# A change to a kernel

A Trainium2 kernel in Tile. Each change is traced through the code before it is run; then its result is given, and at the end why.

## The inputs

From the reference program:

~~~python
D_MODEL = 1024
BATCH = 1
SEQ = 256
DEPTH = 2
GRID_W = 64
CTX_LEN = 256
N_EVEN = (DEPTH + 1) // 2
N_ODD = DEPTH // 2
MIX_WIDTH = D_MODEL
DA_HEADS = 4
DA_DK = 64
DA_DV = 2 * DA_DK
MLA_HEADS = 4
MLA_NOPE = 128
MLA_ROPE = 64
MLA_V = 128
MLA_Q_LORA = 256
MLA_KV_LORA = 128
EV_IN = 3 * DA_HEADS * 2 * DA_DK + MLA_Q_LORA + MLA_KV_LORA + MLA_ROPE
NA_HEADS = 16
NA_DH = 64
NA_KH = 8
NA_KW = 16
D_FF = -(-8 * D_MODEL // (3 * 256)) * 256
ROPE_THETA = 10000.0
Q_BLOCK = 128
EPS = 1e-6
NEG_INF = -1e30
CHUNK = 64
PE_DIM = 256
M_HEADS = 4
M_DK = 256
M_DV = 256
M_QK = M_HEADS * M_DK
M_V = M_HEADS * M_DV
CONV_K = 4
R_HEADS = 4
R_DK = 256
R_DV = 512
R_QK = R_HEADS * R_DK
R_V = R_HEADS * R_DV
ROPE_BASE = 10000.0
D_FF_2 = 4 * D_MODEL
IN_SIZES = (M_QK, M_QK, M_V, M_V, M_HEADS, M_HEADS, R_QK, R_QK, R_V, R_V, D_MODEL, D_MODEL)
N_IN = M_QK * 2 + M_V * 2 + M_HEADS * 2 + R_QK * 2 + R_V * 2 + D_MODEL * 2
F_GATE_OFFSET = M_QK * 2 + M_V * 2 + M_HEADS
def setup_inputs(seed=0):
    out = dict(first_inputs(seed))
    for name, value in second_inputs(seed + 1).items():
        if name != "x":
            out[name + "_2"] = value
    return out
def setup_inputs(seed=0):
    import zlib
    import numpy as np
    out = dict(_drawn_inputs(seed))
    spreads = {}
    factors = {'da_q_g': 5.784,
     'da_k_g': 5.042,
     'da_lq1': 200.0,
     'da_lk1': 3.212,
     'da_lq2': 3.305,
     'mla_q_a_g': 8.0,
     'mla_kv_a_g': 5.48,
     'mla_q_g': 8.0,
     'mla_k_g': 8.0,
     'mla_kr_g': 8.0,
     'na_q_g': 8.0,
     'na_k_g': 8.0,
     'na_rpb': 5.832,
     'conv_b_2': 8.0,
     'm_norm_g_2': 3.234,
     'r_norm_g_2': 3.182,
     'b_ff2_2': 3.392,
     'norm3_g_2': 21.02,
     'b_ff1_2': 3.148}
    for name, (base, spread) in spreads.items():
        noise = np.random.default_rng([zlib.crc32(name.encode()), seed]).standard_normal(out[name].shape)
        drawn = base * np.exp(spread * noise) if base else spread * noise
        out[name] = __import__('jax').numpy.asarray(drawn.astype(out[name].dtype))
    for name, factor in factors.items():
        out[name] = (out[name] * factor).astype(out[name].dtype)
    return out
~~~

## The kernel

This version passes the check below. Parts that the changes do not touch are left out, as marked.

~~~python
import math
import numpy as np
import concourse.bacc as bacc
import concourse.bass as bass
import concourse.tile as tile
from concourse import mybir
from concourse.bass_utils import run_bass_kernel_spmd
F32 = mybir.dt.float32
FR = mybir.dt.float32r
AF = mybir.ActivationFunctionType
OP = mybir.AluOpType
X = mybir.AxisListType.X
PSUM = bass.MemoryType.PSUM
P = 128
D = 1024
EPS = 1e-6
# ... lines 17 to 22 stand in the diff
WIN_AT = {"mq": 0, "mk": 1024, "mv": 2048, "mo": 3072, "rq": 4104, "rk": 5128, "rv": 6152, "rg": 8200, "gm": 10248, "gr": 11272}
COLS = (
    ("mod_b0", 48), ("mod_b1", 48), ("mix_g0", 8), ("mix_g1", 8), ("ffn_g0", 8), ("ffn_g1", 8),
    ("q_a_g", 2), ("kv_a_g", 1), ("mq_g", 1), ("mk_g", 1), ("da_o_g", 1), ("na_q_g", 1), ("na_k_g", 1),
    ("n1g0", 8), ("n1g1", 8), ("n2g0", 8), ("n2g1", 8), ("n3g0", 8), ("n3g1", 8),
    ("b_mq0", 8), ("b_mk0", 8), ("b_rq0", 8), ("b_rk0", 8), ("b_mq1", 8), ("b_mk1", 8), ("b_rq1", 8), ("b_rk1", 8),
    ("cw0", 64), ("cw1", 64), ("cb0", 16), ("cb1", 16), ("mng0", 8), ("mng1", 8), ("rng0", 16), ("rng1", 16),
    ("bf0", 32), ("bf1", 32),
# ... lines 31 to 35 left out
def offsets(spec):
    at, out = 0, {}
    for n, w in spec:
        out[n] = (at, w)
        at += w
    return out, at
COL_AT, NCOL = offsets(COLS)
ROW_AT, NROW = offsets(ROWS)
class Act:
    def __init__(self, net, kt, ntok):
        self.wide = ntok == 512
        n = (kt + 3) // 4
        self.h = [net.slot([P, 4, 512], FR) for _ in range(n)]
        self.l = [net.slot([P, 4, 512], FR) for _ in range(n)] if self.wide else self.h
# ... lines 50 to 64 left out
        return self.h[k // 4][:, k % 4, :self.ntok]
    def mlo(self, k):
        o = 0 if self.wide else 256
        return self.l[k // 4][:, k % 4, o:o + self.ntok]
class Net:
    def __init__(self, tc, a, dbg=None):
        self.tc, self.nc, self.a = tc, tc.nc, a
# ... lines 72 to 77 stand in the diff
        return f"{s}{self.n}"
    def slot(self, shape, dt=F32):
        return self.slots.tile(shape, dt, name=self.uid("a"), tag="a")
    def s2(self, shape=(P, 512), dt=F32):
        return self.scr.tile(list(shape), dt, name=self.uid("s"), tag="s")
    def tiny(self, n, dt=F32):
        return self.tin.tile([P, n], dt, name=self.uid("t"), tag="t" if n <= 16 else f"t{n}")
    def mm(self):
        return self.ps.tile([P, 512], F32, name=self.uid("m"), tag="mm", bufs=4)
    def at(self):
        return self.ps.tile([P, 512], F32, name=self.uid("q"), tag="at", bufs=3)
    def ob(self):
        return self.ps.tile([P, 512], F32, name=self.uid("o"), tag="o", bufs=1)
    def col(self, name, k=None):
        o, w = COL_AT[name]
        return self.pcol[:, o:o + w] if k is None else self.pcol[:, o + k:o + k + 1]
# ... lines 94 to 96 left out
    def chunk(self, src, k0, nk, n):
        nc = self.nc
        raw = self.wp.tile([P, nk, n], F32, name=self.uid("wr"), tag="wr", bufs=4)
        nc.sync.dma_start(raw, src[:, k0:k0 + nk, :])
        hi = self.wp.tile([P, nk, n], FR, name=self.uid("wh"), tag="wh", bufs=5)
        lo = self.wp.tile([P, nk, n], FR, name=self.uid("wl"), tag="wl", bufs=5)
        nc.scalar.copy(hi, raw)
        self.turn += 1
        e = nc.gpsimd if self.turn % self.pool_share == 0 else nc.vector
        e.tensor_tensor(lo, raw, hi.bitcast(F32), op=OP.subtract)
        return hi, lo
    def mm3(self, out, ah, al, bh, bl, first, last):
        nc = self.nc
        nc.tensor.matmul(out, ah, bh, start=first, stop=False)
        nc.tensor.matmul(out, ah, bl, start=False, stop=False)
        nc.tensor.matmul(out, al, bh, start=False, stop=last)
    def gemm(self, src, kt, n, toks, evac, order="k", first=0):
        chunks = [(k, min(2, kt - k)) for k in range(0, kt, 2)]
        chunks = chunks[first // 2:] + chunks[:first // 2]
        outs = [None] * len(toks)
        ws = []
        def run(i, c):
            act, ta, t = toks[i]
            if c == 0:
                outs[i] = self.mm()
            o = outs[i][:, :n]
            (k0, nk), (wh, wl) = chunks[c], ws[c]
            end = c == len(chunks) - 1
            for j in range(nk):
                self.mm3(o, act.hi(k0 + j, ta), act.lo(k0 + j, ta), wh[:, j, :], wl[:, j, :], c == 0 and j == 0, end and j == nk - 1)
            if end:
                evac(t, o)
        if order == "t":
            ws += [self.chunk(src, k0, nk, n) for k0, nk in chunks]
# ... lines 131 to 133 left out
        else:
            for c, (k0, nk) in enumerate(chunks):
                ws.append(self.chunk(src, k0, nk, n))
                for i in range(len(toks)):
                    run(i, c)
    def gemm_t(self, src, kt, act, fs, evac):
        n = act.ntok
        per = 512 // n
        outs = [self.mm() for _ in range(4 // per)]
        for k0 in range(0, kt, 2):
            nk = min(2, kt - k0)
            wh, wl = self.chunk(src, k0, nk, 512)
            for i, f in enumerate(fs):
                o = outs[i // per][:, i % per * n:(i % per + 1) * n]
                c = slice(f * P, (f + 1) * P)
                for j in range(nk):
                    k = k0 + j
                    self.mm3(o, wh[:, j, c], wl[:, j, c], act.mhi(k), act.mlo(k), k == 0 and i % per == 0, k == kt - 1 and i % per == per - 1)
                if k0 + nk == kt and i % per == per - 1:
                    o = outs[i // per]
                    evac(i // per, o if per == 1 else o.rearrange("p (f t) -> p f t", f=2))
    def transpose(self, srcs):
        o = self.at()
        for j, s in enumerate(srcs):
            self.nc.tensor.transpose(o[:, j * P:(j + 1) * P], s, self.ident)
        return o
    def split(self, o, n, act, k, t, scale=None, gains=None):
        nc = self.nc
        src = o[:, :n * P].rearrange("p (j t) -> p j t", t=P)
        h, l = act.hin(k, n, t), act.lon(k, n, t)
        if gains is not None:
            y = self.s2((P, n, P))
            nc.vector.tensor_tensor(y, src, gains[:, :, None].to_broadcast([P, n, P]), op=OP.mult)
            src = y
        if scale is None:
            nc.scalar.copy(h, src)
            self.turn3 = getattr(self, "turn3", 0) + 1
            e = nc.gpsimd if gains is not None and self.turn3 % 2 else nc.vector
            e.tensor_tensor(l, src, h.bitcast(F32), op=OP.subtract)
        else:
            nc.scalar.activation(h, src, AF.Copy, scale=scale)
            nc.vector.scalar_tensor_tensor(l, src, scale, h.bitcast(F32), op0=OP.mult, op1=OP.subtract)
    def rsqrt(self, var, n):
        r = self.tiny(n)
        self.nc.gpsimd.tensor_tensor(r, var, self.mhalf[:, :n], op=OP.pow)
        return r
    def rstd(self, x):
        nc = self.nc
        ss = self.tiny(2)
# ... lines 183 to 188 left out
    def normed(self, x, act, t, a, b=None):
        nc = self.nc
        r = self.rstd(x)
        for j in range(2):
# ... lines 193 to 199 left out
            for i in range(4):
# ... lines 201 to 204 left out
                else:
                    nc.scalar.activation(y[:, c], o[:, c], AF.Identity, scale=a[:, k:k + 1], bias=b[:, k:k + 1])
            y = y.rearrange("p (j t) -> p j t", t=P)
            h = act.hin(4 * j, 4, t)
            nc.scalar.copy(h, y)
            nc.vector.tensor_tensor(act.lon(4 * j, 4, t), y, h.bitcast(F32), op=OP.subtract)
    def raw(self, o):
        r = self.s2()[:, :o.shape[1]]
        self.nc.scalar.copy(r, o)
        return r
    def head_rms(self, o, g, d):
        nc = self.nc
        sq = self.s2()
        nc.scalar.activation(sq[:, :g * d], o, AF.Square)
        ss = self.tiny(g)
        nc.vector.tensor_reduce(ss, sq[:, :g * d].rearrange("p (g d) -> p g d", d=d), axis=X, op=OP.add)
        m = self.tiny(g)
        nc.vector.tensor_scalar(m, ss, 1.0 / d, EPS, op0=OP.mult, op1=OP.add)
        return self.rsqrt(m, g)
    def scaled(self, o, r, g, d):
        y = self.s2()
        self.nc.vector.tensor_tensor(y[:, :g * d].rearrange("p (g d) -> p g d", d=d), o.rearrange("p (g d) -> p g d", d=d),
                                     r[:, :, None].to_broadcast([P, g, d]), op=OP.mult)
        return y
    def rope(self, q, tab, t, g, gain):
# ... lines 230 to 244 left out
        nc.vector.tensor_tensor(yv, yv, zv, op=OP.add)
        return y
    def softmax(self, o, n, scale, sums):
        nc = self.nc
        mx = self.tiny(1)
        nc.vector.tensor_reduce(mx, o[:, :n], axis=X, op=OP.max)
        nm = self.tiny(1)
        self.last = nc.vector.tensor_scalar(nm, mx, -scale, None, op0=OP.mult)
        e = self.s2()
        nc.scalar.activation(e[:, :n], o[:, :n], AF.Exp, scale=scale, bias=nm, accum_out=sums)
        return e
    def pv(self, out, e, n, vs):
        nc = self.nc
        nk = n // P
        o = self.transpose([e[:, i * P:(i + 1) * P] for i in range(nk)])
        pt = self.s2()
        self.turn2 = getattr(self, "turn2", 0) + 1
        if self.turn2 % 2:
            nc.scalar.copy(pt[:, :n], o[:, :n])
        else:
            nc.vector.tensor_copy(pt[:, :n], o[:, :n])
        for i in range(nk):
            nc.tensor.matmul(out, pt[:, i * P:(i + 1) * P], vs[i], start=(i == 0), stop=(i == nk - 1))
    def gates(self, l, idx, conds):
        nc = self.nc
        gt = self.slot([P, 2, D])
        for c in range(conds):
            for j in range(2):
                o = self.at()
# ... lines 274 to 277 left out
                nc.scalar.copy(gt[:, c, j * 512:(j + 1) * 512], o)
        return gt
    def modulation(self, l, k0, k1, conds, pool=(), early=False):
        nc = self.nc
        m, acc = self.mod[l], self.macc
        box = {}
        def step(k):
            if early:
                if k % 2 == 0:
                    box[0] = self.slot([P, 2, D])
                    nc.sync.dma_start(box[0], self.a["mod_w"][l, k:k + 2].rearrange("k p d -> p k d"))
                w = box[0][:, k % 2, :]
            else:
                w = self.kp.tile([P, D], F32, name=self.uid("mw"), tag="mw", bufs=2)
                nc.sync.dma_start(w, self.a["mod_w"][l, k])
            for c in range(conds):
                for j in range(2):
                    s = slice(j * 512, (j + 1) * 512)
                    out = w[:, s] if c == conds - 1 else self.kp.tile([P, 512], F32, name=self.uid("mj"), tag="mj", bufs=2)
# ... lines 297 to 305 stand in the diff
                    nc.vector.tensor_tensor(m[:, c, k0:k1], acc[:, l, 0, c, k0:k1], acc[:, l, 1, c, k0:k1], op=OP.add)
# ... lines 307 to 315 stand in the diff
        self.nc.vector.scalar_tensor_tensor(a, m[:, c, shift * 8 + 8:shift * 8 + 16], 1.0, g, op0=OP.add, op1=OP.mult)
        return a, m[:, c, shift * 8:shift * 8 + 8]
    def add_gated(self, xt, gate):
        def evac(nb):
            def f(t, o):
                x, c = xt(t)
                s = slice(nb * 512, (nb + 1) * 512)
                tmp = self.s2()
                self.nc.vector.tensor_tensor(tmp, o, gate[:, c, s], op=OP.mult)
                self.nc.gpsimd.tensor_tensor(x[:, s], x[:, s], tmp, op=OP.add)
            return f
        return evac
    def run(self):
        tc, nc, a = self.tc, self.nc, self.a
        with tc.tile_pool(name="k", bufs=1) as self.keep, tc.tile_pool(name="w", bufs=1) as self.wp, \
                tc.tile_pool(name="a", bufs=12) as self.slots, tc.tile_pool(name="s", bufs=14) as self.scr, \
                tc.tile_pool(name="t", bufs=24) as self.tin, tc.tile_pool(name="ps", bufs=1, space=PSUM) as self.ps:
            with tc.tile_pool(name="k1", bufs=1) as self.kp:
                self.constants()
                self.first()
            with tc.tile_pool(name="k2", bufs=1, reuse_waits="tile") as self.kp:
                self.second()
    def const(self, name, shape):
        t = (self.keep if name in ("pcol", "ident", "gb") else self.kp).tile(shape, F32, name=name, tag=name)
        self.nc.sync.dma_start(t, self.a[name])
        return t
    def constants(self):
# ... lines 343 to 349 left out
        self.macc = self.kp.tile([P, 2, 2, 2, 48], F32, name="macc")
        self.mod = [self.kp.tile([P, 2, 48], F32, name=f"mod{l}") for l in range(2)]
        self.pcol = self.const("pcol", [P, NCOL])
        for f in self.modulation(0, 0, 16, 2, {(k, 1) for k in range(16) if k % 3}, early=True):
            f()
        self.side = self.modulation(0, 16, 40, 2, {(k, 1) for k in range(16, 40)})
# ... lines 356 to 367 left out
    def first(self):
# ... lines 369 to 371 left out
        for n in ("da_q", "da_k", "ml_q", "ml_k"):
            c = self.kp.tile([P, 2, 64], F32, name="c" + n)
            s = self.kp.tile([P, 2, 64], F32, name="s" + n)
# ... lines 375 to 377 left out
        lam = self.lam()
        aff = [self.affine(0, 0, self.col("mix_g0"), c) for c in range(2)]
        h = Act(self, 8, 512)
        for t in TOK:
            x, c = self.token(t)
            self.normed(x, h, t, *aff[c])
        y = self.even(h, tabs, lam)
# ... lines 385 to 390 stand in the diff
            self.gemm(a["w_out"][0, nb], 8, 512, [(y, t, t) for t in TOK], ev(nb), first=4)
        self.dbg("x_mix0", self.x)
        self.dbg("c_mix0", self.ctx)
        aff = [self.affine(0, 3, self.col("ffn_g0"), c) for c in range(2)]
        h = Act(self, 8, 512)
        for t in TOK:
            x, c = self.token(t)
            self.normed(x, h, t, *aff[c])
        self.side = self.modulation(0, 40, 48, 2) + self.modulation(1, 0, 16, 2) + self.modulation(1, 16, 48, 1)
        self.swiglu(0, h, TOK, [4, 4, 3], 2)
# ... lines 401 to 406 stand in the diff
            x, c = self.token(t)
            self.normed(x, hx if t < 2 else hc, t % 2, *aff[c])
        y = self.odd(hx, hc)
        gate = self.gates(1, 2, 1)
        ev = self.add_gated(self.token, gate)
        for nb in range(2):
            self.gemm(a["w_out"][1, nb], 8, 512, [(y, t, t) for t in range(2)], ev(nb), first=4)
        self.dbg("x_mix1", self.x)
        aff = self.affine(1, 3, self.col("ffn_g1"), 0)
# ... lines 416 to 420 left out
    def lam(self):
        nc = self.nc
        s = self.tiny(2)
        for i, (q, k) in enumerate((("lq1", "lk1"), ("lq2", "lk2"))):
            junk = self.s2()
            nc.vector.scalar_tensor_tensor(junk[:, :64], self.row(q), 1.0, self.row(k), op0=OP.mult, op1=OP.mult,
                                           accum_out=s[:, i:i + 1])
        e = self.tiny(2)
        nc.scalar.activation(e, s, AF.Exp)
        lam = self.kp.tile([P, 1], F32, name="lam")
        nc.vector.scalar_tensor_tensor(lam, e[:, 0:1], 0.8 - 0.6 * math.exp(-0.3 * 0), e[:, 1:2], op0=OP.add, op1=OP.subtract)
        return lam
    def even(self, h, tabs, lam):
        nc, a = self.nc, self.a
        toks = [(h, t, t) for t in TOK]
        dqT, dkT = self.slot([P, 4, 512]), self.slot([P, 4, 512])
        dv = self.slot([P, 4, 512])
        def qk(dst, name):
            def f(t, o):
                o = self.raw(o)
                q = self.scaled(o, self.head_rms(o, 8, 64), 8, 64)
                y = self.rope(q.rearrange("p (g d) -> p g d", d=64), tabs[name], t, 8, self.row(name))
                o2 = self.transpose([y[:, i * P:(i + 1) * P] for i in range(4)])
                nc.scalar.copy(dst[:, :, t * P:(t + 1) * P], o2.rearrange("p (j t) -> p j t", t=P))
            return f
        cT = Act(self, 3, 512)
        rT = self.slot([P, 4, 512])
        def low(t, o):
            ss = self.tiny(3)
# ... lines 450 to 452 left out
            for i, (c0, n) in enumerate(parts):
                nc.scalar.activation(junk[:, c0:c0 + n], o[:, c0:c0 + n], AF.Square, scale=n ** -0.5, accum_out=ss[:, i:i + 1])
            m = self.tiny(3)
            nc.vector.tensor_scalar(m, ss, EPS, None, op0=OP.add)
            r = self.rsqrt(m, 3)
            q = self.s2()
            for i, (c0, n) in enumerate(parts):
# ... lines 460 to 462 left out
            o2 = self.transpose([q[:, 0:P], q[:, P:2 * P], q[:, 2 * P:3 * P], k[:, 0:P]])
            self.split(o2, 3, cT, 0, t, gains=self.pcol[:, COL_AT["q_a_g"][0]:COL_AT["q_a_g"][0] + 3])
            nc.scalar.copy(rT[:, 2, t * P:(t + 1) * P], o2[:, 384:512])
        self.gemm(a["ev1"], 8, 448, toks, low)
        self.gemm(a["ev0"][0], 8, 512, toks, qk(dqT, "da_q"))
        self.gemm(a["ev0"][1], 8, 512, toks, qk(dkT, "da_k"))
        self.gemm(a["ev0"][2], 8, 512, toks, lambda t, o: nc.scalar.copy(dv[:, t, :], o))
        y = Act(self, 8, 512)
        self.diff_attend(y, dqT, dkT, dv, lam)
        qT, kT = self.slot([P, 4, 512]), self.slot([P, 4, 512])
        mv = self.slot([P, 4, 512])
        def uq(b):
            def f(t, o):
                o = self.raw(o)
                q = self.scaled(o, self.head_rms(o, 2, 192), 2, 192)[:, :384].rearrange("p (g d) -> p g d", d=192)
                y = self.rope(q[:, :, 128:192], tabs["ml_q"], t, 2, self.row("ml_q"))
                o2 = self.transpose([q[:, 0, 0:P], q[:, 1, 0:P], y[:, 0:P]])
                nc.scalar.activation(qT[:, 2 * b:2 * b + 2, t * P:(t + 1) * P], o2[:, :256].rearrange("p (j t) -> p j t", t=P),
                                     AF.Copy, scale=self.col("mq_g"))
                nc.vector.tensor_copy(rT[:, b, t * P:(t + 1) * P], o2[:, 256:384])
            return f
        def ukv(b):
            def f(t, o):
                ov = self.raw(o).rearrange("p (g d) -> p g d", d=256)
                sq = self.s2()
                sv = sq[:, :256].rearrange("p (g d) -> p g d", d=P)
                nc.scalar.activation(sv, ov[:, :, 0:P], AF.Square)
                ss, m = self.tiny(2), self.tiny(2)
                nc.vector.tensor_reduce(ss, sv, axis=X, op=OP.add)
                nc.vector.tensor_scalar(m, ss, 1.0 / P, EPS, op0=OP.mult, op1=OP.add)
                r = self.rsqrt(m, 2)
                k = self.s2()
                nc.vector.tensor_tensor(k[:, :256].rearrange("p (g d) -> p g d", d=P), ov[:, :, 0:P],
                                        r[:, :, None].to_broadcast([P, 2, P]), op=OP.mult)
                nc.scalar.copy(mv[:, t, b * 256:(b + 1) * 256].rearrange("p (g d) -> p g d", d=P), ov[:, :, P:256])
                o2 = self.transpose([k[:, 0:P], k[:, P:2 * P]])
                nc.scalar.activation(kT[:, 2 * b:2 * b + 2, t * P:(t + 1) * P], o2[:, :256].rearrange("p (j t) -> p j t", t=P),
                                     AF.Copy, scale=self.col("mk_g"))
            return f
        for b in range(2):
            self.gemm(a["uq"][b], 2, 384, [(cT, t, t) for t in TOK], uq(b))
# ... lines 504 to 559 stand in the diff
        kT = [self.slot([P, 4, 512]) for _ in range(2)]
        vt = [self.slot([P, 4, 512]) for _ in range(2)]
        xt = [(hx, 0, 0), (hx, 1, 1)]
        ct = [(hc, 0, 2), (hc, 1, 3)]
        qg = self.kp.tile([P, 1], F32, name="qg")
        nc.vector.tensor_scalar(qg, self.col("na_q_g"), 64 ** -0.5, None, op0=OP.mult)
        def qk(dst, g):
            def f(t, o):
                o = self.raw(o)
                q = self.scaled(o, self.head_rms(o, 8, 64), 8, 64)
                o2 = self.transpose([q[:, i * P:(i + 1) * P] for i in range(4)])
                nc.scalar.activation(dst[:, :, t * P:(t + 1) * P], o2.rearrange("p (j t) -> p j t", t=P), AF.Copy, scale=g)
            return f
        y = Act(self, 8, 256)
        for b in range(2):
# ... lines 575 to 599 stand in the diff
        n = h.ntok
        b0 = 0
        ev = None
        for nb in parts:
            hid = Act(self, 2 * nb, n)
            for b in range(nb):
                box = {}
                def evac(i, o, b=b, box=box, hid=hid):
                    if (i % 2 if n == 512 else i) == 0:
                        box[0] = self.s2(o.shape)
                        nc.scalar.activation(box[0], o, AF.Silu)
                        return
                    s = box.pop(0)
                    self.last = nc.vector.tensor_tensor(s, s, o, op=OP.mult)
                    hi, lo = (hid.mhi(2 * b + i // 2), hid.mlo(2 * b + i // 2)) if n == 512 else hid.m2(2 * b)
                    nc.scalar.copy(hi, s)
                    e = nc.gpsimd if (b + i // 2) % 2 else nc.vector
                    e.tensor_tensor(lo, s, hi.bitcast(F32), op=OP.subtract)
# ... lines 618 to 623 stand in the diff
                self.gemm(src, 2 * nb, 512, [(hid, t, t) for t in tiles], ev(nb2))
            b0 += nb
    def bias_row(self, l, at, n=512):
        b = self.s2()
        self.nc.sync.dma_start(b[:, :n], self.a["brow"][l:l + 1, at:at + n].to_broadcast([P, n]))
        return b
    def second(self):
        nc, a = self.nc, self.a
        self.onesm = self.kp.tile([P, P], F32, name="onesm")
# ... lines 633 to 651 left out
    def layer(self, l):
# ... lines 653 to 657 left out
        for t in range(2):
            self.normed(x[:, t, :], h, t, self.col(f"n1g{l}"))
        def conv(dst, name, c0):
            def evac(b):
                def f(i, o):
                    acc = self.s2((P, 2, 256))
                    z = self.s2((P, 2, 256))
                    for j in range(2):
                        k = 4 * b + 2 * i + j
                        ch = c0 + k
                        w = lambda q: self.col(f"cw{l}", q * 16 + ch)
                        nc.scalar.activation(z[:, j, :], o[:, j, :], AF.Identity, bias=self.col(f"b_{name}{l}", k))
                        nc.scalar.activation(acc[:, j, :], z[:, j, :], AF.Identity, scale=w(3), bias=self.col(f"cb{l}", ch))
                        for q in (2, 1, 0):
                            s = 3 - q
                            nc.vector.scalar_tensor_tensor(acc[:, j, s:], z[:, j, :256 - s], w(q), acc[:, j, s:], op0=OP.mult, op1=OP.add)
                    nc.scalar.activation(z, acc, AF.Tanh, scale=0.5)
                    k = 4 * b + 2 * i
                    nc.vector.scalar_tensor_tensor(dst[:, k:k + 2, :], z, 1.0, acc, op0=OP.add, op1=OP.mult)
# ... lines 677 to 679 left out
        mv = self.slot([P, 2, D])
        for b in range(2):
            bias = self.bias_row(l, b * 512)
            self.gemm(win("mv", b), 8, 512, xt(h), lambda t, o, b=b, bias=bias: nc.vector.tensor_tensor(
                mv[:, t, b * 512:(b + 1) * 512], o, bias, op=OP.add))
# ... lines 685 to 690 left out
        for hd in range(4):
            o = self.at()
            for k in range(2):
                nc.tensor.matmul(o[:, :256], mk[:, 2 * hd + k, 0:P], mq[:, 2 * hd + k, :], start=(k == 0), stop=(k == 1))
            for k in range(2):
                nc.tensor.matmul(o[:, 256:384], mk[:, 2 * hd + k, P:256], mq[:, 2 * hd + k, P:256], start=(k == 0), stop=(k == 1))
            s = self.s2()
            nc.vector.scalar_tensor_tensor(s[:, :384], o[:, :384], 256 ** -0.5 * 0.25, dt[:, hd, :], op0=OP.mult, op1=OP.mult)
            c = slice(hd * 256, (hd + 1) * 256)
            for t in range(2):
                o = self.at()
                parts = ((0, 0),) if t == 0 else ((P, 0), (256, 1))
                for rhs, dst in ((None, o[:, 256:257]), (mv, o[:, 0:256])):
                    for i, (at, kt) in enumerate(parts):
                        nc.tensor.matmul(dst, s[:, at:at + P], self.onesm[:, 0:1] if rhs is None else rhs[:, kt, c],
                                         start=(i == 0), stop=(i == len(parts) - 1))
                den = self.tiny(1)
                nc.scalar.activation(den, o[:, 256:257], AF.Abs)
                r = self.tiny(1)
                nc.vector.tensor_tensor(r, den, em[:, t * 4 + hd:t * 4 + hd + 1], op=OP.max)
                nc.vector.reciprocal(r, r)
                sc, b = self.layernorm(o[:, 0:256], r)
                nc.scalar.activation(ym[:, t, c], o[:, 0:256], AF.Identity, scale=sc, bias=b)
# ... lines 714 to 733 left out
        def turn(dst, name):
            def evac(b):
                def f(i, o):
                    k = 4 * b + 2 * i
                    z, cz, sz = (self.s2((P, 2, 256)) for _ in range(3))
                    for j in range(2):
                        nc.scalar.activation(z[:, j, :], o[:, j, :], AF.Identity, bias=self.col(f"b_{name}{l}", k + j))
                    nc.vector.tensor_tensor(cz, z, cosb, op=OP.mult)
                    nc.gpsimd.tensor_tensor(sz, z, sinb, op=OP.mult)
                    nc.vector.tensor_tensor(dst[:, k, :], cz[:, 0, :], sz[:, 1, :], op=OP.subtract)
                    nc.vector.tensor_tensor(dst[:, k + 1, :], sz[:, 0, :], cz[:, 1, :], op=OP.add)
                return f
            for b in range(2):
                self.gemm_t(win(name, b), 8, h, range(4), evac(b))
# ... lines 748 to 750 left out
        for b in range(4):
            bias = self.bias_row(l, 2048 + b * 512)
# ... lines 753 to 755 left out
        for hd in range(4):
# ... lines 757 to 775 left out
            bias = self.bias_row(l, 4096 + hd * 512)
            act = yr[hd] = Act(self, 4, 256)
            def rg(t, o, hd=hd, yn=yn, bias=bias, act=act):
# ... lines 779 to 783 left out
                o2 = self.transpose([z[:, i * P:(i + 1) * P] for i in range(4)])
# ... lines 785 to 790 left out
            def f(t, o):
                c = slice(b * 512, (b + 1) * 512)
                nc.vector.scalar_tensor_tensor(gr[:, t, c], gr[:, t, c], 1.0, o, op0=OP.add, op1=OP.mult)
                nc.gpsimd.tensor_tensor(mg[:, t, c], mg[:, t, c], gr[:, t, c], op=OP.add)
# ... lines 795 to 803 left out
            def f(t, o):
                c = slice(b * 512, (b + 1) * 512)
                nc.vector.tensor_tensor(x[:, t, c], x[:, t, c], o, op=OP.add)
# ... lines 807 to 813 left out
        for b in range(2):
            bias = self.s2()
# ... lines 816 to 848 left out
            def f(t, o):
                c = slice(b * 512, (b + 1) * 512)
                th = self.s2()
                nc.scalar.activation(th, o, AF.Tanh, scale=0.5)
                nc.vector.scalar_tensor_tensor(th, th, 1.0, pe[:, t, c], op0=OP.add, op1=OP.mult)
                nc.vector.scalar_tensor_tensor(x[:, t, c], th, 0.5, x[:, t, c], op0=OP.mult, op1=OP.add)
# ... lines 855 to 858 left out
    def tanh_gate(self, dst, l, name, at, h):
        nc = self.nc
        for b in range(2):
            bias = self.bias_row(l, at + b * 512)
            def f(t, o, b=b, bias=bias):
                z = self.s2()
                nc.vector.tensor_tensor(z, o, bias, op=OP.add)
                nc.scalar.activation(dst[:, t, b * 512:(b + 1) * 512], z, AF.Tanh, scale=0.5)
            self.gemm(self.a["win"][l, WIN[name][0] + b], 8, 512, [(h, 0, 0), (h, 1, 1)], f)
    def layernorm(self, o, r):
# ... lines 869 to 871 left out
        mv = self.tiny(2)
# ... lines 873 to 892 left out
        wh, wl = self.s2((P, 8, 8), FR), self.s2((P, 8, 8), FR)
        nc.scalar.copy(wh, raw)
        nc.vector.tensor_tensor(wl, raw, wh.bitcast(F32), op=OP.subtract)
# ... lines 896 to 906 left out
        na, e, d, s, s2, q, mn, lf = (g() for _ in range(8))
# ... lines 908 to 912 left out
        v.tensor_tensor(s2, s, s, op=OP.mult)
# ... lines 914 to 977 left out
def layout(i):
# ... lines 979 to 1015 left out
    rpb = np.where(ok[None], f["na_rpb"][0][:, dr, dc], np.float32(NEG))
# ... lines 1017 to 1036 left out
    pr = {}
# ... lines 1038 to 1040 left out
        pr[n] = f["da_" + n][0]
# ... lines 1042 to 1046 left out
    ar, ac = (t // 64)[:, None] * inv, (t % 64)[:, None] * inv
# ... lines 1048 to 1072 left out
~~~

## The check

Each version is built for the chip and then run in the instruction-level simulator with its race detector on. The run must end, and the outputs must be finite and agree with the reference within bounds. A version can fail by a data race, a semaphore race, a deadlock, NaN or inf, wrong values, a read of memory that it has not written, or a refusal by the build. The simulator fills memory that was never written with NaN and refuses most reads of bytes that still belong to an earlier tile. Tile gives a tile its slot at its first write; tiles of one tag take their slots in the order in which the code first writes them, while other ready work may be reordered; a deadlock over slots is found when the kernel is built. The race detector takes semaphore waits and drains, with what follows from them, as order. Queue order serves between TensorE's matmuls and transposes, except in the row-tile case below; on another engine it does not order a compute instruction's write after an earlier compute instruction's read, whatever the distance. It also counts as data races, when nothing orders them, two engines on one PSUM bank and 32-partition quadrant, reads included; two matmuls from different row tiles of one tiling mode into one bank and quadrant; and two Pool instructions in which different Q7 cores both read or both write the same 16 partitions, the cores being counted from each operand's start partition. A wait on an engine's compute instruction covers its earlier compute instructions. Most reads of SBUF or PSUM bytes last written under another tensor's name are refused, padding included.

## Change 1, to the kernel above

~~~diff
--- before.py
+++ after.py
@@ -17,6 +17,7 @@
 NEG = -1e30
 FT = 22
 TOK = (2, 3, 0, 1)
+ENGINES = {mybir.EngineType.PE, mybir.EngineType.Activation, mybir.EngineType.DVE}
 WIN = {}
 for _n, _b in (("mq", 2), ("mk", 2), ("mv", 2), ("mo", 2), ("rq", 2), ("rk", 2), ("rv", 4), ("rg", 4), ("gm", 2), ("gr", 2)):
     WIN[_n] = (sum(b for _, b in WIN.values()), _b)
@@ -72,6 +73,7 @@
         self.dbg = dbg or (lambda *x: None)
         self.n = 0
         self.turn = 0
+        self.late = [[]]
         self.pool_share = 3
     def uid(self, s):
         self.n += 1
@@ -297,9 +299,13 @@
                     ac = acc[:, l, j, c, k:k + 1]
                     if (k, c) in pool:
                         nc.gpsimd.tensor_tensor(out, w[:, s], self.cb[:, c, s], op=OP.mult)
-                        nc.scalar.activation(out, out, AF.Copy, accum_out=ac)
+                        self.late[-1].append(lambda out=out, ac=ac: nc.scalar.activation(out, out, AF.Copy, accum_out=ac))
                     else:
                         nc.vector.scalar_tensor_tensor(out, w[:, s], 1.0, self.cb[:, c, s], op0=OP.mult, op1=OP.mult, accum_out=ac)
+            self.late[-1].append(lambda: end(k))
+            if early:
+                self.settle()
+        def end(k):
             if k == k1 - 1:
                 o, _ = COL_AT[f"mod_b{l}"]
                 for c in range(conds):
@@ -307,9 +313,18 @@
                     nc.vector.tensor_tensor(m[:, c, k0:k1], m[:, c, k0:k1], self.pcol[:, o + k0:o + k1], op=OP.add)
         return [lambda k=k: step(k) for k in range(k0, k1)]
     def chores(self, ins, n):
+        if len(self.late) > 1:
+            for f in self.late.pop(0):
+                f()
+        self.late.append([])
         with self.tc.issue_after(ins.ins):
             for _ in range(min(n, len(self.side))):
                 self.side.pop(0)()
+    def settle(self):
+        for fs in self.late:
+            for f in fs:
+                f()
+        self.late = [[]]
     def affine(self, l, shift, g, c):
         a = self.tiny(8)
         m = self.mod[l]
@@ -385,6 +400,7 @@
         self.dbg("mod0", self.mod[0])
         self.load_x()
         assert not self.side
+        self.settle()
         gate = self.gates(0, 2, 2)
         ev = self.add_gated(self.token, gate)
         for nb in range(2):
@@ -401,6 +417,7 @@
         self.dbg("x_0", self.x)
         self.dbg("c_0", self.ctx)
         assert not self.side
+        self.settle()
         aff = [self.affine(1, 0, self.col("mix_g1"), c) for c in range(2)]
         hx, hc = Act(self, 8, 256), Act(self, 8, 256)
         for t in TOK:
@@ -504,56 +521,181 @@
         kvA = _Shift(cT, 2)
         for b in range(2):
             self.gemm(a["ukv"][b], 1, 512, [(kvA, t, t) for t in TOK], ukv(b))
+        self.latent_attend(y, qT, kT, rT, mv)
+        return y
+    def attend(self, units, tiles, side=0):
+        nc = self.nc
+        steps = {}
+        def at(step, rank, fn):
+            steps.setdefault(step, []).append((rank, len(steps.get(step, [])), fn))
+        for k, u in enumerate(units):
+            d = {}
+            def score(u=u, d=d):
+                d["o"] = u["score"]()
+            def largest(u=u, d=d):
+                d["nm"] = []
+                for o in d["o"]:
+                    if u.get("bias"):
+                        u["bias"](o)
+                    mx, nm = self.tiny(1), self.tiny(1)
+                    nc.vector.tensor_reduce(mx, o[:, :u["n"]], axis=X, op=OP.max)
+                    self.last = nc.vector.tensor_scalar(nm, mx, -u["scale"], None, op0=OP.mult)
+                    d["nm"].append(nm)
+            def expo(u=u, d=d):
+                d["e"] = []
+                for o, nm, sm in zip(d["o"], d["nm"], u["sums"]):
+                    e = self.s2()
+                    nc.scalar.activation(e[:, :u["n"]], o[:, :u["n"]], AF.Exp, scale=u["scale"], bias=nm, accum_out=sm)
+                    d["e"].append(e)
+            def mix(u=u, d=d):
+                if u.get("mix"):
+                    u["mix"](d["e"])
+                if side:
+                    self.chores(self.last, side)
+            def turn(u=u, d=d):
+                d["pt"] = self.transpose([d["e"][0][:, i * P:(i + 1) * P] for i in range(u["n"] // P)])
+            def move(u=u, d=d, k=k):
+                n = u["n"]
+                pt = self.s2()
+                if k % 2:
+                    nc.scalar.copy(pt[:, :n], d["pt"][:, :n])
+                else:
+                    nc.vector.tensor_copy(pt[:, :n], d["pt"][:, :n])
+                d["pt"] = pt
+            def value(u=u, d=d):
+                out, vs = u["out"](), u["vs"]
+                for i, v in enumerate(vs):
+                    nc.tensor.matmul(out, d["pt"][:, i * P:(i + 1) * P], v, start=(i == 0), stop=(i == len(vs) - 1))
+            at(k, 3, score)
+            at(k, 4, largest)
+            at(k, 7, expo)
+            at(k + 1, 2, mix)
+            at(k + 2, 6, turn)
+            at(k + 3, 1, move)
+            at(k + 3, 5, value)
+            for lag, rank, fn in tiles.get(k, ()):
+                at(k + 3 + lag, rank, fn)
+        with self.tc.manual_schedule(engines=ENGINES):
+            for step in sorted(steps):
+                for _, _, fn in sorted(steps[step], key=lambda x: x[:2]):
+                    fn()
+    def closing(self, box, r, g, d, rms, done):
+        nc = self.nc
+        m = {}
+        def first():
+            m["q"] = self.scaled(box["out"], r(), g, d)
+        def square():
+            m["sq"] = self.s2()
+            nc.scalar.activation(m["sq"], m["q"], AF.Square)
+        def mean():
+            ss, m["m"] = self.tiny(g), self.tiny(g)
+            nc.vector.tensor_reduce(ss, m["sq"].rearrange("p (g d) -> p g d", d=d), axis=X, op=OP.add)
+            nc.vector.tensor_scalar(m["m"], ss, 1.0 / d, EPS, op0=OP.mult, op1=OP.add)
+            m["r"] = self.rsqrt(m["m"], g)
+        def second():
+            m["q"] = self.scaled(m["q"], m["r"], g, d)
+        def turn():
+            m["o"] = self.transpose([m["q"][:, i * P:(i + 1) * P] for i in range(4)])
+        def end():
+            done(m["o"])
+        if not rms:
+            return [(1, 0, first), (2, 8, turn), (3, 0, end)]
+        return [(1, 0, first), (1, 9, square), (2, 0, mean), (3, 0, second), (4, 8, turn), (5, 0, end)]
+    def diff_attend(self, y, dqT, dkT, dv, lam):
+        nc = self.nc
+        og = self.kp.tile([P, 1], F32, name="og")
+        nc.vector.tensor_scalar(og, self.col("da_o_g"), 1.0 - (0.8 - 0.6 * math.exp(-0.3 * 0)), None, op0=OP.mult)
+        units, tiles = [], {}
         for t in TOK:
             k0 = 0 if t < 2 else 256
             n = 512 - k0
             tq = slice(t * P, (t + 1) * P)
-            out = self.ob()
-            sm = self.tiny(4)
+            sm = self.tiny(8)
+            box = {}
             for hd in range(4):
-                o = self.mm()
-                r = slice((hd % 2) * 64, (hd % 2) * 64 + 64)
-                nc.tensor.matmul(o[:, :n], qT[:, hd, tq], kT[:, hd, k0:512], start=True, stop=False)
-                nc.tensor.matmul(o[:, :n], rT[r, hd // 2, tq], rT[r, 2, k0:512], start=False, stop=True)
-                e = self.softmax(o, n, 192 ** -0.5, sm[:, hd:hd + 1])
-                self.chores(self.last, 1)
-                self.pv(out[:, hd * P:(hd + 1) * P], e, n, [mv[:, (k0 // P) + i, hd * P:(hd + 1) * P] for i in range(n // P)])
-            r = self.tiny(4)
-            nc.vector.reciprocal(r, sm)
-            q = self.scaled(out, r, 4, P)
-            o2 = self.transpose([q[:, i * P:(i + 1) * P] for i in range(4)])
-            self.split(o2, 4, y, 4, t)
-        return y
-    def diff_attend(self, y, dqT, dkT, dv, lam):
-        nc = self.nc
-        og = self.kp.tile([P, 1], F32, name="og")
-        nc.vector.tensor_scalar(og, self.col("da_o_g"), 1.0 - (0.8 - 0.6 * math.exp(-0.3 * 0)), None, op0=OP.mult)
+                def score(hd=hd, n=n, tq=tq, k0=k0):
+                    out = []
+                    for i in range(2):
+                        o = self.mm()
+                        r = slice(i * 64, (i + 1) * 64)
+                        nc.tensor.matmul(o[:, :n], dqT[r, hd, tq], dkT[r, hd, k0:512], start=True, stop=True)
+                        out.append(o)
+                    return out
+                def mix(es, hd=hd, n=n, sm=sm):
+                    c = self.tiny(1)
+                    nc.vector.reciprocal(c, sm[:, 4 + hd:5 + hd])
+                    nc.vector.tensor_scalar(c, c, sm[:, hd:hd + 1], lam, op0=OP.mult, op1=OP.mult)
+                    self.last = nc.vector.scalar_tensor_tensor(es[0][:, :n], es[1][:, :n], c, es[0][:, :n], op0=OP.mult, op1=OP.subtract)
+                def out(hd=hd, box=box):
+                    if hd == 0:
+                        box["out"] = self.ob()
+                    return box["out"][:, hd * P:(hd + 1) * P]
+                units.append(dict(score=score, n=n, scale=64 ** -0.5, sums=[sm[:, hd:hd + 1], sm[:, 4 + hd:5 + hd]], mix=mix, out=out,
+                                  vs=[dv[:, (k0 // P) + i, hd * P:(hd + 1) * P] for i in range(n // P)]))
+            def r(sm=sm):
+                r = self.tiny(4)
+                nc.vector.reciprocal(r, sm[:, 0:4])
+                nc.vector.tensor_scalar(r, r, -1.0, None, op0=OP.mult)
+                return r
+            tiles[len(units) - 1] = self.closing(box, r, 4, P, True, lambda o, t=t: self.split(o, 4, y, 0, t, scale=og))
+        self.attend(units, tiles, 1)
+    def latent_attend(self, y, qT, kT, rT, mv):
+        nc = self.nc
+        units, tiles = [], {}
         for t in TOK:
             k0 = 0 if t < 2 else 256
             n = 512 - k0
             tq = slice(t * P, (t + 1) * P)
-            out = self.ob()
+            sm = self.tiny(4)
+            box = {}
+            for hd in range(4):
+                def score(hd=hd, n=n, tq=tq, k0=k0):
+                    o = self.mm()
+                    r = slice((hd % 2) * 64, (hd % 2) * 64 + 64)
+                    nc.tensor.matmul(o[:, :n], qT[:, hd, tq], kT[:, hd, k0:512], start=True, stop=False)
+                    nc.tensor.matmul(o[:, :n], rT[r, hd // 2, tq], rT[r, 2, k0:512], start=False, stop=True)
+                    return [o]
+                def out(hd=hd, box=box):
+                    if hd == 0:
+                        box["out"] = self.ob()
+                    return box["out"][:, hd * P:(hd + 1) * P]
+                units.append(dict(score=score, n=n, scale=192 ** -0.5, sums=[sm[:, hd:hd + 1]], out=out,
+                                  vs=[mv[:, (k0 // P) + i, hd * P:(hd + 1) * P] for i in range(n // P)]))
+            def r(sm=sm):
+                r = self.tiny(4)
+                nc.vector.reciprocal(r, sm)
+                return r
+            tiles[len(units) - 1] = self.closing(box, r, 4, P, False, lambda o, t=t: self.split(o, 4, y, 4, t))
+        self.attend(units, tiles, 1)
+    def near_attend(self, y, b, qT, kT, vt):
+        nc, a = self.nc, self.a
+        units, tiles = [], {}
+        for t in range(2):
             sm = self.tiny(8)
-            for hd in range(4):
-                es = []
-                for i in range(2):
-                    o = self.mm()
-                    r = slice(i * 64, (i + 1) * 64)
-                    nc.tensor.matmul(o[:, :n], dqT[r, hd, tq], dkT[r, hd, k0:512], start=True, stop=True)
-                    es.append(self.softmax(o, n, 64 ** -0.5, sm[:, 4 * i + hd:4 * i + hd + 1]))
-                c = self.tiny(1)
-                nc.vector.reciprocal(c, sm[:, 4 + hd:5 + hd])
-                nc.vector.tensor_scalar(c, c, sm[:, hd:hd + 1], lam, op0=OP.mult, op1=OP.mult)
-                c2 = nc.vector.scalar_tensor_tensor(es[0][:, :n], es[1][:, :n], c, es[0][:, :n], op0=OP.mult, op1=OP.subtract)
-                self.chores(c2, 1)
-                self.pv(out[:, hd * P:(hd + 1) * P], es[0], n, [dv[:, (k0 // P) + i, hd * P:(hd + 1) * P] for i in range(n // P)])
-            r = self.tiny(4)
-            nc.vector.reciprocal(r, sm[:, 0:4])
-            nc.vector.tensor_scalar(r, r, -1.0, None, op0=OP.mult)
-            q = self.scaled(out, r, 4, P)
-            q = self.scaled(q, self.head_rms(q, 4, P), 4, P)
-            o2 = self.transpose([q[:, i * P:(i + 1) * P] for i in range(4)])
-            self.split(o2, 4, y, 0, t, scale=og)
+            box = {}
+            for hh in range(8):
+                pr, r = hh // 2, slice((hh % 2) * 64, (hh % 2) * 64 + 64)
+                def score(t=t, hh=hh, pr=pr, r=r, box=box):
+                    if hh % 4 == 0:
+                        box["b"] = self.wp.tile([P, 4, 256], F32, name=self.uid("bi"), tag="wr", bufs=4)
+                        nc.sync.dma_start(box["b"], a["rpb"][t, 2 * b + hh // 4])
+                    o = self.at()
+                    nc.tensor.matmul(o, qT[r, 4 * b + pr, t * P:(t + 1) * P], kT[r, pr, :], start=True, stop=True)
+                    return [o]
+                def bias(o, hh=hh, box=box):
+                    nc.vector.tensor_tensor(o[:, :256], o[:, :256], box["b"][:, hh % 4, :], op=OP.add)
+                def out(hh=hh, box=box):
+                    if hh == 0:
+                        box["out"] = self.ob()
+                    return box["out"][:, hh * 64:(hh + 1) * 64]
+                units.append(dict(score=score, bias=bias, n=512, scale=1.0, sums=[sm[:, hh:hh + 1]], out=out,
+                                  vs=[vt[:, j, hh * 64:hh * 64 + 64] for j in range(4)]))
+            def rr(sm=sm):
+                r = self.tiny(8)
+                nc.vector.reciprocal(r, sm)
+                return r
+            tiles[len(units) - 1] = self.closing(box, rr, 8, 64, False, lambda o, t=t: self.split(o, 4, y, 4 * b, t))
+        self.attend(units, tiles)
     def odd(self, hx, hc):
         nc, a = self.nc, self.a
         qT = self.slot([P, 8, 256])
@@ -575,25 +717,7 @@
             self.gemm(a["od"][2 + b], 8, 512, ct + xt, qk(kT[b], self.col("na_k_g")))
             self.gemm(a["od"][b], 8, 512, xt, qk(qT[:, 4 * b:4 * b + 4, :], qg))
             self.gemm(a["od"][4 + b], 8, 512, xt + ct, lambda t, o, b=b: nc.scalar.copy(vt[b][:, t, :], o))
-            for t in range(2):
-                out = self.ob()
-                sm = self.tiny(8)
-                for q4 in range(2):
-                    bias = self.wp.tile([P, 4, 256], F32, name=self.uid("bi"), tag="wr", bufs=4)
-                    nc.sync.dma_start(bias, a["rpb"][t, 2 * b + q4])
-                    for i in range(4):
-                        hh = 4 * q4 + i
-                        pr, r = hh // 2, slice((hh % 2) * 64, (hh % 2) * 64 + 64)
-                        o = self.mm() if hh % 2 else self.at()
-                        nc.tensor.matmul(o, qT[r, 4 * b + pr, t * P:(t + 1) * P], kT[b][r, pr, :], start=True, stop=True)
-                        nc.vector.tensor_tensor(o[:, :256], o[:, :256], bias[:, i, :], op=OP.add)
-                        e = self.softmax(o, 512, 1.0, sm[:, hh:hh + 1])
-                        self.pv(out[:, hh * 64:hh * 64 + 64], e, 512, [vt[b][:, j, hh * 64:hh * 64 + 64] for j in range(4)])
-                r = self.tiny(8)
-                nc.vector.reciprocal(r, sm)
-                q = self.scaled(out, r, 8, 64)
-                o2 = self.transpose([q[:, i * P:(i + 1) * P] for i in range(4)])
-                self.split(o2, 4, y, 4 * b, t)
+            self.near_attend(y, b, qT, kT[b], vt[b])
         return y
     def swiglu(self, l, h, tiles, parts, conds):
         nc, a = self.nc, self.a
@@ -618,6 +742,8 @@
                 self.gemm_t(a["ffi"][l, b0 + b], 8, h, (0, 2, 1, 3) if n == 512 else (0, 1, 2, 3), evac)
                 self.chores(self.last, 6)
             if ev is None:
+                if l == 0:
+                    self.settle()
                 ev = self.add_gated(self.token, self.gates(l, 5, conds))
             for nb2 in range(2):
                 src = a["ffo"][l, nb2][:, 2 * b0:2 * (b0 + nb), :]
~~~

### Trace

1. The diff, hunk by hunk.
 - `ENGINES` names PE, Activation and DVE.
 - `self.late = [[]]` is a list of deferred closures.
 - `modulation.step` defers the ScalarE accumulation over `out` (a half of an `mw` tile) and `end(k)`, which writes `m`. Early steps settle at once.
 - `chores` pops the oldest list before tracing new steps; `settle` empties all lists.
 - `first` and `swiglu` gain settle calls.
 - `attend` and `closing` pipeline the three attentions under `manual_schedule`. They touch PSUM tags `mm` (4), `at` (3), `o` (1), and SBUF tags `s` (14), `t` (24), `wr` (4).
 - `diff_attend`, `latent_attend` and `near_attend` supply units; near scores now all use `at`.

2. Does deferral strand an `mw` slot (bufs=2)? Call 1 finds one list, appends a second, and step 16 fills it. Call 2 pops the empty first list; step 17 fills another. Call 3 pops step 16's closures, runs its `nc.scalar.activation(out, out, ...)`, and only then traces step 18's `dma_start(w, ...)`. Two `mw` tiles are live at most, and the third is written after the first one's last reader in code order. The same holds in the middle (step 28 after late 26) and at the end (step 39 after late 37). Does `mj` suffer? It serves c = 0 only, and the pool set is `{(k, 1) ...}`, so no late closure holds an `mj` tile. No slot cycle here.

3. Are the late results ready for their readers? Steps 16 to 39 number 24. `diff_attend` makes 4 tiles × 4 heads = 16 calls and `latent_attend` 16 more, so `side` empties and later calls keep popping. `end(39)` sits behind step 39's activations in the same list, and lists are popped first to last, so every `acc` column is written before the add. `self.settle()` precedes `gates(0, 2, 2)` (columns 16-23) and `affine(0, 3)`. `affine(0, 0)` uses columns 0-15 from the early steps, each settled at once. `dbg("mod0")` comes before the settle, but by default it does nothing.

4. The feed-forward: `modulation(0, 40, 48, 2)` is 8 steps, and the first part of `[4, 4, 3]` makes 4 calls of 6 = 24 pops. All 8 steps are traced before `if l == 0: self.settle()`, so `gates(0, 5)` reads finished columns. The remaining 32 of the 56 steps fit the 7 × 6 = 42 pops left, and the settle after the assert closes them before `affine(1, 0)`. These modulations have `pool=()`, so only `end` is late, and six steps per call hold no `mw` tile beyond their DVE read.

5. Closures: `end` is bound in `modulation` before any step runs, and `lambda: end(k)` takes the k of its own `step` call. In the units, `hd`, `n`, `tq`, `k0`, `box`, `sm`, `hh`, `pr` and `r` are default arguments. `b`, `kT` and `vt` are parameters of `near_attend`. The lambdas bind `t=t`. Nothing is picked up late.

6. Is `ob` (one bank) reused before it is read? For the first tile the last unit is k = 3, whose `value` runs at step 6, rank 5. `first` runs at step 7, rank 0, and reads `box["out"]`. Unit 4's `value` is at step 7, rank 5, and takes a fresh `ob` there. The DVE read is traced before the PE write, so the single slot frees in code order. The next tile has its own `box`. The last tile (k = 15) closes at steps 19 to 23, and `steps` holds those keys.

7. Do heads corrupt each other inside that bank? The Trainium skill's PSUM page says that a `first_mm` matmul clears written-bits over the whole bank × quadrants, not the data. Each `value` runs its whole group of 2 or 4 matmuls before the next head's `start=True`, so no open group loses its bits.

8. `mm`: a diff unit takes two tiles at rank 3 and `expo` reads both at rank 7 of the same step; a latent unit takes one. Four banks suffice. `at` is tighter in `near_attend`. At step s, `move` frees the old transpose at rank 1, `score` takes one at rank 3, `turn` a second at rank 6, `expo` frees the score at rank 7, and a closing `turn` takes another at rank 8. That closing tile is read at the next step's rank 0, before the next score. At most two tiles are live, against three slots. 4 + 3 + 1 = 8 banks, as before.

9. Row tiles: near heads alternate partitions 0-63 and 64-127, and both now write `at` banks. Can two row tiles meet in one bank and quadrant? A bank passes to another score only after `expo` on ScalarE has read it, and `expo` follows the DVE maximum, which waits for the matmul. The new matmul waits for that release, so the order runs through semaphores and not merely through the PE queue. Diff heads place their two row tiles in separate `mm` tiles.

10. `s` tiles at the busiest point in diff: two `e` of the present unit, one of s-1 after `mix`, one of s-2 until `turn`, one `pt`, and two or three in closing. That is about eight of 14. Small tiles: two or three `sm`, `mx`/`nm` pairs, `c`, and closing statistics, below 24.

11. Overlapping closings: diff tile A ends at step 11, rank 0 (7 through 11), and tile B's `first` is also at step 11, rank 0. The insertion index puts A first; each has its own `m`. `square` at rank 9 reads `q` written at rank 0; `mean` at the next step reads `sq`; `second` reads the Pool `rsqrt` result.

12. Can pinned queues wait in a ring? A late ScalarE accumulation waits for a Pool multiply traced two calls earlier, which waits for a DMA, which waits for a slot whose last reader is traced earlier still. DVE `second` waits for Pool `rsqrt`, which needs only the earlier `mean`. Every wait points backwards in code order. `issue_after` adds edges from `self.last`, already traced: the `mix` result in diff, the `nm` write in latent. Both are DVE instructions that stand earlier in the pinned order.

13. Values: `sums` maps map 0 to column hd and map 1 to column 4 + hd, as before. The sign flip `-1.0`, `scale=og`, and `vs` lengths n // P (2 for t = 2, 3 and 4 for t = 0, 1) match the removed loops. Near bias: the DMA into `box["b"]` is issued at hh 0 and 4, and `bias` runs in the same step's `largest`. The add on PSUM columns 0-255 has one PSUM tensor input, which VectorE allows. In `diff_attend`, a `y` tile that takes a slot of `h` waits for `h`, whose last readers are the earlier gemms.

14. Weighing: no printed line yields a fault. The internals of `manual_schedule` are not shown, so a refusal or a deadlock found at build is the residual risk. The riskiest new access is the late ScalarE accumulation over `mw`, closed by `for f in self.late.pop(0)` standing before the new steps. The forecast is a pass.

Verdict before the run: it passes the check (chance of passing: 80 in 100).

### Result

The version passed the check.

## Why change 1 passed

A near version deadlocked:

~~~text
DeadlockException: Deadlock detected!
Tile mw317_1323 (needed by I-1324, InstDMACopy from kernel.py::294) is waiting for a slot of tag 'mw' of pool 'k1' (bufs=2); all of that tag's slots are held by mw291_1262, mw303_1290.
Tile wh852_2888 (needed by I-2890, InstTensorCopy from kernel.py::105) is waiting for a slot of tag 'wh' of pool 'w' (bufs=5); all of that tag's slots are held by wh546_1958, wh587_2084, wh628_2210, wh663_2300, wh845_2854.
Tile wr871_3022 (needed by I-3023, InstDMACopy from kernel.py::102) is waiting for a slot of tag 'wr' of pool 'w' (bufs=4); all of that tag's slots are held by wr851_2886, wr854_2916, wr857_2946, wr864_2988.
[cut]
~~~

From that version to this one:

~~~diff
--- before.py
+++ after.py
@@ -314,5 +314,5 @@
         return [lambda k=k: step(k) for k in range(k0, k1)]
     def chores(self, ins, n):
-        if len(self.late) > 2:
+        if len(self.late) > 1:
             for f in self.late.pop(0):
                 f()
~~~

The tightest place is tag `mw`, `bufs=2`. For the pool set `{(k, 1) ...}` the deferred `nc.scalar.activation(out, out, AF.Copy, accum_out=ac)` is the last reader of a half of `w`, so each side step holds its tile until its list is popped. `if len(self.late) > 1:` keeps this within two. Call 1 appends a list that step 16 fills. Call 2 pops the empty first list, and step 17 fills another. Call 3 issues step 16's readers before step 18 writes a third `mw` tile.

With `> 2`, call 2 pops nothing and call 3 pops the empty list. Step 18's DMA then needs a slot while the readers of steps 16 and 17 are not yet issued; step 16's would come in call 4. The message says this: `mw317_1323` waits for a slot, with both held by `mw291_1262` and `mw303_1290`. That these are the tiles of steps 18, 16 and 17 is likely, since the message prints no step numbers. The `wh` and `wr` waits listed after it are likely knock-on; the message is cut.

The rule comes from the code (`bufs=2`, the pop) and the builder's message: while all of its tag's slots are held, a tile gets one only when an earlier holder has had its last use, here its late ScalarE reader.

The trace in hindsight. Step 2 decided it: it ran calls 1, 2 and 3 by hand and found that step 16's readers are popped before step 18's `dma_start`, with two `mw` tiles live at most. The near run confirms that count from the other side. Step 14 left the internals of `manual_schedule` open; the pass settles that this version builds without a slot deadlock and ends within the checker's bounds. A simulator pass leaves a run on the chip open: not run.

To carry over. When a change defers the last reader of a rotating tile to a later call in a region whose engines are pinned by `manual_schedule`, run the first few calls by hand and check that the oldest reader is issued before the write that needs its slot; there the allowed lag is bounded by `bufs`.
